# A change to a kernel

A Trainium2 kernel in Tile. Each change is traced through the code before it is run; then its result is given, and at the end why.

## The inputs

From the reference program:

~~~python
D_MODEL = 1024
BATCH = 1
SEQ = 512
DEPTH = 2
HEAD_DIM = 64
DSW_GROUPS = ((128, 1), (512, 4), (2048, 16))
DSW_HEADS_PER_GROUP = 4
DSW_HEADS = DSW_HEADS_PER_GROUP * len(DSW_GROUPS)
SB_HEADS = D_MODEL // (4 * HEAD_DIM)
W_A = DSW_HEADS * HEAD_DIM
W_B = SB_HEADS * HEAD_DIM
OUT_A = DSW_HEADS_PER_GROUP * HEAD_DIM
OUT_B = W_B
N_IN = 3 * W_A + 3 * W_B + 2 * D_MODEL
BLOCK = 128
D_FF = 2816
CONV_WIDTH = 3
RMS_EPS = 1e-6
N_MEM = 256
EPS = 1e-6
SC_WIDTH = D_MODEL // 2
SC_GROUPS = 8
CONV_K = 3
POOL_WIDTH = D_MODEL // 2
POOL_WINDOWS = (2, 4, 8, 16)
POOL_GROUP = POOL_WIDTH // len(POOL_WINDOWS)
EVEN_IN = 3 * SC_WIDTH + POOL_WIDTH
EVEN_MIX = SC_WIDTH + POOL_WIDTH
ML_HEADS = 4
ML_HEAD_DIM = 128
ML_WIDTH = ML_HEADS * ML_HEAD_DIM
ML_CHUNK = 64
MLA_HEADS = 8
QK_NOPE = 64
QK_ROPE = 32
V_DIM = 64
Q_LORA = 384
KV_LORA = 256
MLA_WIDTH = MLA_HEADS * V_DIM
Q_BLOCK = 128
ROPE_THETA = 10000.0
ODD_SPLIT = tuple(int(v) for v in np.cumsum(ODD_SIZES)[:-1])
def setup_inputs(seed=0):
    out = dict(first_inputs(seed))
    for name, value in second_inputs(seed + 1).items():
        if name != "x":
            out[name + "_2"] = value
    return out
def setup_inputs(seed=0):
    import zlib
    import numpy as np
    out = dict(_drawn_inputs(seed))
    spreads = {}
    factors = {'b_gate': 8.0,
     'conv_b': 4.266,
     'norm_xattn_g_2': 8.0,
     'mem_norm_g_2': 5.883,
     'od_q_norm_g_2': 8.0,
     'od_kv_norm_g_2': 8.0,
     'od_ml_norm_g_2': 3.228}
    for name, (base, spread) in spreads.items():
        noise = np.random.default_rng([zlib.crc32(name.encode()), seed]).standard_normal(out[name].shape)
        drawn = base * np.exp(spread * noise) if base else spread * noise
        out[name] = __import__('jax').numpy.asarray(drawn.astype(out[name].dtype))
    for name, factor in factors.items():
        out[name] = (out[name] * factor).astype(out[name].dtype)
    return out
~~~

## The kernel

This version passes the check below. Parts that the changes do not touch are left out, as marked.

~~~python
import concourse.bass as bass
import concourse.tile as tile
from concourse import mybir
F32 = mybir.dt.float32
F32R = mybir.dt.float32r
I32 = mybir.dt.int32
AF = mybir.ActivationFunctionType
ALU = mybir.AluOpType
AX = mybir.AxisListType
MUL, ADD, SUB, MAX = ALU.mult, ALU.add, ALU.subtract, ALU.max
P = 128
S = 512
# ... lines 13 to 29 left out
def dsl(start, n, step=1):
    return bass.ds(start, n, step=step)
class Ctx:
# ... lines 33 to 47 left out
    def t(self, name="t", dt=F32, shape=(P, S)):
        return self.pg.tile(list(shape), dt, tag="t", bufs=self.NT, name=self.nm(name))
    def ps(self, shape=(P, S)):
        return self.pps.tile(list(shape), F32, tag="ps", bufs=8, name=self.nm("ps"))
    def small(self, name, shape, dt=F32, bufs=4):
        n = 1
        for s in shape[1:]:
            n *= s
        tag = f"s{n}"
        return self.pg.tile(list(shape), dt, tag=tag, bufs=8, name=self.nm(name))
# ... lines 58 to 60 left out
        self.raw, self.hl, self.todo = {}, {}, []
# ... lines 62 to 65 left out
        t = self.pw.tile([P, 2048], F32, tag="raw", bufs=3, name=self.nm("raw"))
        n = c["kc"] * c["rc"]
        v = t[:, 0:n].rearrange("p (k c) -> p k c", k=c["kc"])
        for dst, src in c["dma"]:
            self.nc.sync.dma_start(v[dst], src)
        self.raw[i] = v
        self.loaded += 1
    def _start_split(self):
# ... lines 74 to 78 left out
        hi = self.pw.tile([P, 2048], F32R, tag="hi", bufs=2, name=self.nm("hi"))[:, 0:n].rearrange("p (k c) -> p k c", k=c["kc"])
        lo = self.pw.tile([P, 2048], F32R, tag="lo", bufs=2, name=self.nm("lo"))[:, 0:n].rearrange("p (k c) -> p k c", k=c["kc"])
        self.hl[i] = (hi, lo)
        nc, raw = self.nc, self.raw[i]
# ... lines 83 to 88 left out
        if c["split"] is None:
            kc = c["kc"]
            step = max(1, min(kc, 512 // c["rc"]))
# ... lines 92 to 98 left out
    def pump(self, npieces=None):
        if npieces is None:
            left, self.ticks = self.ticks, max(1, self.ticks - 1)
            if not self.todo and self.nsplit < min(len(self.chunks), self.cur + self.ahead):
                self._start_split()
            npieces = -(-len(self.todo) // max(1, left - 1))
        self._pieces(npieces)
        while self.loaded < min(len(self.chunks), self.nsplit - (1 if self.todo else 0) + 3):
            self._load()
# ... lines 108 to 117 left out
    ahead = 1
    ticks = 2
    def next(self, name, ticks=2):
        i = self.cur
        assert self.chunks[i]["name"] == name, (self.chunks[i]["name"], name)
        self.hl.pop(i - 2, None)
        self.ahead = 1
        while self.nsplit <= i or (self.nsplit == i + 1 and self.todo):
            self.pump(1)
        self.cur = i + 1
        self.ticks = ticks
        return self.hl.pop(i)
    def bg(self, gen):
        self.bgs.append(gen)
        return gen
    def step(self):
        for g in list(self.bgs):
            if g not in self.bgs:
                continue
            try:
                next(g)
            except StopIteration:
                if g in self.bgs:
                    self.bgs.remove(g)
    def finish(self, g):
        while g in self.bgs:
            try:
                next(g)
            except StopIteration:
                self.bgs.remove(g)
# ... lines 148 to 152 left out
    def tick(self, *evacs):
        self.pump()
        later, self.later = self.later, []
        for e in evacs:
            self.evac(e)
        for f in later:
            f()
        self.step()
        self.flush()
# ... lines 162 to 170 left out
    def mm3(self, out, wh, wl, xh, xl, first, last):
        mm = self.nc.tensor.matmul
        mm(out, lhsT=wh, rhs=xh, start=first, stop=False)
        mm(out, lhsT=wh, rhs=xl, start=False, stop=False)
        mm(out, lhsT=wl, rhs=xh, start=False, stop=last)
    def split(self, src, name, scale=None):
# ... lines 177 to 179 left out
        n = src.shape[-1]
        hv, lv = h[:, 0:n], l[:, 0:n]
        if scale is None:
            nc.scalar.activation(hv, src, AF.Copy)
            nc.vector.tensor_tensor(lv, src, hv.bitcast(F32), op=SUB)
        else:
            nc.scalar.activation(hv, src, AF.Copy, scale=scale)
            nc.vector.scalar_tensor_tensor(lv, src, scale, hv.bitcast(F32), op0=MUL, op1=SUB)
        return hv, lv
def slice_k(a, b):
    return (slice(None), slice(a, b), slice(None))
def chunk(name, dma, kc, rc, oc=None, split=None, zero=None):
    return dict(name=name, dma=dma, kc=kc, rc=rc, oc=oc or rc, split=split, zero=zero)
def wchunk(name, w, r0, kc, c0, nc_=256):
    src = w[r0:r0 + kc * P, c0:c0 + nc_].rearrange("(k p) c -> p k c", p=P)
    return chunk(name, [(slice_k(0, kc), src)], kc, nc_)
def make_plan(a):
    pl = []
    for l in range(2):
        w = a["w_in"][l]
        for nme, c0 in (("qb", 2304), ("kb", 2560), ("vb", 2816), ("q0", 0), ("k0", 768), ("q1", 256), ("k1", 1024),
                        ("q2", 512), ("k2", 1280), ("v0", 1536), ("v1", 1792), ("v2", 2048)):
            pl.append(wchunk(nme, w, 0, 8, c0))
# ... lines 203 to 214 left out
    al = slice(None)
    for l in range(2):
        if l == 0:
# ... lines 218 to 221 left out
            for i in range(2):
                for nme, c0 in (("gc", 512), ("xa", 1024), ("gbb", 0)):
                    pl.append(wchunk(nme, w, 0, 8, c0 + 256 * i))
                    if i == 0 and nme == "gc":
# ... lines 226 to 228 left out
        else:
# ... lines 230 to 233 left out
            sl = lambda a, n: (al, al, slice(a, a + n))
            pl.append(chunk("cg", [(sl(0, 128), wv[:, :, 2312:2440]), (sl(128, 8), wv[:, :, 2048:2056]), (sl(136, 32), wv[:, :, 2696:2728])],
                            8, 168, oc=256, zero=sl(128, 128),
                            split=[((al, slice(k, k + 4), slice(0, 128)),) * 2 for k in (0, 4)]
                            + [(sl(d0, n), sl(s0, n)) for d0, s0, n in ((128, 128, 4), (160, 132, 4), (192, 136, 32), (224, 152, 16), (240, 136, 16))]))
            for i in range(2):
                pl.append(wchunk("qm", w, 0, 8, 256 * i))
# ... lines 241 to 243 left out
                            for k in range(2) for s in range(2)]
            pl.append(ukv)
            for i in range(2):
                src = a["od_w_uq_2"][0][:, 384 * i:384 * i + 384].rearrange("(k p) c -> p k c", p=P)
                sp = [(lambda t, d0=d0, n=n: t.rearrange("p k (h c) -> p k h c", h=4)[:, :, :, d0:d0 + n],
# ... lines 249 to 255 stand in the diff
                pl.append(wchunk("oo", a["od_w_out_2"][0], 0, 8, 256 * i))
        for i in range(2):
            pl.append(wchunk("xq", a["xattn_wq_2"][l], 0, 8, 256 * i))
        pl += kvc[1][2 * l:2 * l + 2]
        for i in range(4):
# ... lines 261 to 273 left out
class Kern(Ctx):
    NT = 44
    def setup(self):
        nc, a, pc = self.nc, self.a, self.pc
        self.x = [pc.tile([P, S], F32, tag=f"x{j}", name=f"x{j}") for j in range(KT)]
# ... lines 279 to 282 left out
        raw = self.pw.tile([P, 2048], F32, tag="raw", bufs=3, name="raw0").rearrange("p (k c) -> p k c", k=KT)
        self.raw[0] = raw
        self.loaded = 1
        for j in range(KT):
            nc.sync.dma_start(self.x[j], a["xT"][j])
            if j % 2 == 0:
                dst, src = first[j // 2]
                nc.sync.dma_start(raw[dst], src)
# ... lines 291 to 299 left out
    def setup2(self):
# ... lines 301 to 304 left out
        nc.gpsimd.tensor_scalar(self.hbias, self.pcol("b_gate", 0, 32), 0.5, 0.0, op0=MUL, op1=ADD)
        self.gfm = pc.tile([P, KT], F32, tag="gfm", name="gfm")
        nc.gpsimd.tensor_tensor(self.gfm, self.pcol("norm_f", 0, 8), self.pcol("norm_mix_g_2", 0, 8), op=MUL)
    def pcol(self, name, i, n=1):
        c = PCOL[name] + i
        return self.prm[:, c:c + n]
    def norm_begin(self, gain, gain2=None):
        self.norm_ready = False
        self.ngain, self.ngain2 = gain, gain2
        self.xh, self.xl = [None] * KT, [None] * KT
        self.sqs = [[], []]
    def sumsq(self, src, slot, scale=None, apart=False, to=0, dve=False):
        nc = self.nc
        n = src.shape[-1]
        acc = self.sqs[slot]
        q = self.t("sq")[:, 0:n]
        if scale is None:
            nc.scalar.activation(q, src, AF.Square)
        else:
            nc.scalar.activation(q, src, AF.Square, scale=scale)
        if not acc or apart:
            acc.append(q)
        else:
            (nc.vector if dve else nc.gpsimd).tensor_tensor(acc[to], acc[to], q, op=ADD)
    def norm_tile(self, j):
        g = self.ngain(j)
        self.xh[j], self.xl[j] = self.split(self.x[j], "x", scale=g)
# ... lines 332 to 351 left out
        ps = self.ps()
# ... lines 353 to 360 left out
        ps = self.ps()
        for T in range(nt):
            self.nc.tensor.matmul(ps[:, T * P:(T + 1) * P], lhsT=r[:, T:T + 1].to_broadcast([P, P]), rhs=self.ident, start=True, stop=True)
        return ps[:, 0:nt * P]
    def norm_gen(self, perm=False, rows=True):
# ... lines 366 to 370 left out
        rcol = self.pc.tile([P, 8], F32, tag="rcol", bufs=2, name=self.nm("rcol"))
# ... lines 372 to 384 left out
        self.rcol = rcol
# ... lines 386 to 390 left out
    def unit(self, ps, hl, nt, ks, first=True, last=True, xs=None, k0=0):
        hi, lo = hl
        xh, xl = xs or (self.xh, self.xl)
# ... lines 394 to 396 left out
    def unit_tok(self, ps, hl, toks, xs=None, rhs=None):
        hi, lo = hl
        xh, xl = xs or (self.xh, self.xl)
        n = len(xh)
        for k in range(n):
            r = (slice(None), k, slice(None)) if rhs is None else None
            rh, rl = (hi[r], lo[r]) if rhs is None else rhs(k)
            self.mm3(ps, xh[k][:, toks], xl[k][:, toks], rh, rl, k == 0, k == n - 1)
    def late_pair(self, hl, early, late, xs=None, mid=None):
        p = (self.ps(), self.ps())
        for nt in range(2 if early else 0):
            self.unit(p[nt], hl, nt, early, last=False, xs=xs)
            self.tick()
        if mid is not None:
            self.bg(mid)
            next(mid)
# ... lines 413 to 416 left out
    def first_pair(self, hl, ev, gen):
        p = self.late_pair(hl, range(0, 6), (6, 7), mid=gen)
        self.tick(lambda: ev(0, p[0]), lambda: ev(1, p[1]))
    def pair(self, name, ev, xs=None, ks=range(8)):
        hl = self.next(name)
        for nt in range(2):
            p = self.ps()
            self.unit(p, hl, nt, list(ks), xs=xs)
            self.tick(lambda p=p, nt=nt: ev(nt, p))
    def x_add(self, j, ps, norm=True):
        self.nc.vector.tensor_tensor(self.x[j], ps, self.x[j], op=ADD)
        if norm:
            self.norm_tile(j)
    def mixer1(self, l):
        nc = self.nc
        va = [self.pv.tile([P, 4, 2, 3, 64], F32, tag="va", bufs=3, name=self.nm("va")) for _ in range(3)]
# ... lines 433 to 436 left out
        def ev_q(dst, key, scale, perm):
            def f(nt, ps):
# ... lines 439 to 445 left out
                if scale is None:
                    nc.vector.tensor_tensor(o, i, r, op=MUL)
                else:
                    nc.vector.scalar_tensor_tensor(o, i, scale, r, op0=MUL, op1=MUL)
            return f
        def v_chunk(name, dst, perm):
            hl = self.next(name, 4)
            for j in range(4):
                p = self.ps()
                self.unit_tok(p[:, 0:256], hl, dsl(j, P, 4) if perm else slice(j * P, (j + 1) * P))
                def ev(p=p, j=j):
                    o, i = dst[:, j], p[:, 0:256]
                    if dst is not vb:
                        o, i = o[:, :, dsl(0, 2, 2)], i.rearrange("p (a b c) -> p a b c", a=2, b=2)
                    c = 4 + j if perm else j
                    nc.scalar.activation(o, i, AF.Copy, scale=self.rcol[:, c:c + 1])
                self.tick(ev)
        if l == 0:
            p = self.late_pair(self.next("qb"), (), range(KT))
            ev = ev_q(qT, "b", 0.125, False)
            self.tick(lambda: ev(0, p[0]), lambda: ev(1, p[1]))
            self.first_pair(self.next("kb"), ev_q(kT, "b", None, False), self.norm_gen(perm=True))
        else:
            self.first_pair(self.next("qb"), ev_q(qT, "b", 0.125, False), self.norm_gen(perm=True))
# ... lines 470 to 473 left out
        gB = self.bg(self.mixer_b(qT, kT, vb, oB))
        st = dict(S={}, m={})
        gS = []
        for g in range(3):
            self.pair(f"q{g}", ev_q(qT, g, 0.125, g > 0))
            self.pair(f"k{g}", ev_q(kT, g, None, g > 0))
            gS.append(self.bg(self.mixer_a_scores(g, qT, kT, st)))
        v_chunk("v0", va[0], False)
        for g in gS:
            self.finish(g)
        gE = self.bg(self.mixer_a_exp(st))
# ... lines 485 to 491 stand in the diff
        def ev_g(dst):
            def f(nt, ps):
                t = self.t("g")
                c = 16 * l + (8 if dst is gb else 0) + len(dst)
                dst.append(t)
                nc.vector.tensor_tensor(t, ps, self.Rb, op=MUL)
                nc.scalar.activation(t, t, AF.Tanh, scale=0.5, bias=self.hbias[:, c:c + 1])
# ... lines 499 to 503 left out
        self.finish(gA)
        mh, ml = [], []
        for i in range(4):
            hl = self.next("br")
            for nt in range(2):
# ... lines 509 to 512 left out
                def ev(pa=pa, pb=pb, j=j):
                    nc.vector.scalar_tensor_tensor(gb[j], gb[j], 1.0, pb, op0=ADD, op1=MUL)
                    nc.vector.scalar_tensor_tensor(ga[j], ga[j], 1.0, pa, op0=ADD, op1=MUL)
                    nc.gpsimd.tensor_tensor(ga[j], ga[j], gb[j], op=ADD)
                    def sp():
                        h, lo = self.split(ga[j], "m", scale=0.5)
                        mh.append(h)
                        ml.append(lo)
                    self.later.append(sp)
                self.tick(ev)
        self.settle()
        self.norm_begin(lambda j: self.pcol("norm2", 8 * l + j))
        self.out_proj("wo", list(zip(mh, ml)))
    def mixer_b(self, qT, kT, vb, oB):
        nc = self.nc
        seg = {0: (0, 0, 512), 1: (1, 0, 384), 3: (1, 384, 128), 2: (2, 0, 256)}
        nc.scalar.preload_act_table_set("natural_log_exp_and_others")
        for hp in range(2):
            po = None
            for hh in range(2):
                h = 2 * hp + hh
                rs = slice(64 * hh, 64 * hh + 64)
                q, k = qT[("b", hp)], kT[("b", hp)]
                z = [self.ps() for _ in range(3)]
                sp = [self.t("sp") for _ in range(3)]
                wid = (512, 512, 256)
                for kt in (0, 1, 3, 2):
                    b, o, n = seg[kt]
                    nc.tensor.matmul(z[b][:, o:o + n], lhsT=k[rs, kt * P:(kt + 1) * P], rhs=q[rs, kt * P:S],
# ... lines 542 to 544 left out
                for b in range(3):
                    nc.scalar.activation(sp[b][:, 0:wid[b]], sp[b][:, 0:wid[b]], AF.Exp, scale=-1.0)
                for b in range(3):
                    nc.scalar.activation(sp[b][:, 0:wid[b]], sp[b][:, 0:wid[b]], AF.Ln, bias=1.0)
                yield
                for b in range(3):
                    nc.vector.scalar_tensor_tensor(sp[b][:, 0:wid[b]], z[b][:, 0:wid[b]], 0.0, sp[b][:, 0:wid[b]], op0=MAX, op1=ADD)
# ... lines 552 to 558 left out
                nc.gpsimd.tensor_tensor(a2[:, P:256], sg[2][:, P:256], sg[3], op=ADD)
                nc.gpsimd.tensor_copy(a1[:, 0:P], sg[1][:, 0:P])
                nc.gpsimd.tensor_tensor(a1[:, P:384], sg[1][:, P:384], a2, op=ADD)
                yield
                later = {0: a1, 1: a2, 2: sg[3]}
                at = [self.t("at") for _ in range(3)]
# ... lines 565 to 569 left out
                for b in range(3):
                    nc.scalar.activation(at[b][:, 0:wid[b]], z[b][:, 0:wid[b]], AF.Exp)
# ... lines 572 to 576 left out
                yield
                if po is None:
                    po = self.ps()
                for kt in range(4):
                    nc.tensor.matmul(po[rs, kt * P:S], lhsT=vb[:, kt, h * 64:(h + 1) * 64], rhs=ag[kt], start=(kt == 0), stop=(kt == 3))
                if hh == 1:
                    oB.append(self.split(po, "oB"))
    def mixer_a_scores(self, g, qT, kT, st):
        nc = self.nc
        m = self.small("m", [P, 4, 4, 2], bufs=3)
        st["m"][g] = m
# ... lines 588 to 591 left out
        for Ts, prev in jobs:
            n = len(Ts)
            w = n * 256
            for par in range(2):
                ps = self.ps()
                rs = slice(64 * par, 64 * par + 64)
# ... lines 598 to 602 left out
                s = self.t("S")
                for i, T in enumerate(Ts):
                    for hp in range(2):
                        st["S"][(g, T, prev, 2 * hp + par)] = s[:, (2 * i + hp) * P:(2 * i + hp + 1) * P]
                bias = self.bias[:, (g + 1 if g else prev), 256 * par:256 * par + 256]
                for i in range(n):
                    nc.vector.tensor_tensor(s[:, 256 * i:256 * i + 256], ps[:, 256 * i:256 * i + 256], bias, op=ADD)
                nc.vector.tensor_reduce(m[:, Ts[0]:Ts[0] + n, dsl(par, 2, 2), prev],
                                        s[:, 0:w].rearrange("p (t h k) -> p t h k", t=n, h=2), axis=AX.X, op=MAX)
            yield
    def mixer_a_exp(self, st):
        nc = self.nc
        m = st["m"]
        m0 = self.small("m0", [P, 4, 4])
        mp = self.small("mp", [P, 4, 4])
        nc.vector.tensor_tensor(m0, m[0][:, :, :, 0], m[0][:, :, :, 1], op=MAX)
        for T in range(4):
            nc.gpsimd.dma_start(mp[32 * T:32 * T + 32, :, :], m0[:, T, :])
        mq = self.small("mq", [P, 4, 4])
        nc.vector.tensor_tensor(mq, m[1][:, :, :, 0], m[2][:, :, :, 0], op=MAX)
        yield
        yield
        nc.vector.tensor_tensor(mq, mq, mp, op=MAX)
        nc.vector.tensor_scalar(mq, mq, -1.0, None, op0=MUL)
        mn = self.small("mn", [P, 4, 4])
        for T in range(4):
            nc.gpsimd.dma_start(mn[:, T, :], mq[32 * T:32 * T + 32, :, :])
        for n, key in enumerate(self.a_order):
            g, T, _ = key
# ... lines 632 to 638 stand in the diff
        nc = self.nc
        def normalize(hp, po):
            o = self.t("oA")
            rec = self.t("rec")
            for hh in range(2):
                a, b = slice(64 * hh, 64 * hh + 64), slice(64 - 64 * hh, 128 - 64 * hh)
                for c in (slice(0, 256), slice(256, 512)):
                    nc.vector.reciprocal(rec[a, c], po[hh][b, c])
                    yield
# ... lines 648 to 650 left out
        for hp in range(2):
# ... lines 652 to 654 left out
            def pv(items):
                for key, hh, pt in items:
                    g, T, pr = key
                    v = va[g][:, T - pr, hp].rearrange("p a c -> p (a c)")[:, 64 * hh:64 * hh + 128]
                    o = po[hh][:, T * P:(T + 1) * P] if g == 0 else po[hh][:, dsl(T, P, 4)]
                    nc.tensor.matmul(o, lhsT=v, rhs=pt, start=not started[hh], stop=False, skip_group_check=True)
                    started[hh] = True
# ... lines 662 to 667 stand in the diff
                    if not pk:
                        break
                    pt = self.ps()
                    for i, key in enumerate(pk):
                        for hh in range(2):
                            nc.tensor.transpose(pt[:, (2 * i + hh) * P:(2 * i + hh + 1) * P], st["S"][key + (2 * hp + hh,)], self.ident)
# ... lines 674 to 676 left out
                    for i, key in enumerate(pk):
                        for hh in range(2):
                            cur.append((key, hh, ts[:, (2 * i + hh) * P:(2 * i + hh + 1) * P]))
                pv(prev)
                prev = cur
                yield
            norms.append(self.bg(normalize(hp, po)))
        for g in norms:
            while g in self.bgs:
                yield
    def ffn(self, l, after, conv):
        nc = self.nc
        first = True
        for f0, f1 in FPARTS:
            end = f1 == FPARTS[-1][1]
            ah, al = [], []
            for f in range(f0, f1, 2):
                g = []
                def ev_a(nt, ps, f=f, g=g):
                    t = self.t("a")
                    nc.vector.tensor_tensor(t, ps, self.Rb, op=MUL)
                    if conv:
                        c = l * 66 + f + nt
                        y = self.t("y")
                        nc.scalar.activation(y, t, AF.Identity, scale=self.pcol("conv_w", c + 44), bias=self.pcol("conv_b", l * 22 + f + nt))
                        nc.vector.scalar_tensor_tensor(y[:, 1:S], t[:, 0:S - 1], self.pcol("conv_w", c + 22), y[:, 1:S], op0=MUL, op1=ADD)
                        nc.vector.scalar_tensor_tensor(y[:, 2:S], t[:, 0:S - 2], self.pcol("conv_w", c), y[:, 2:S], op0=MUL, op1=ADD)
# ... lines 704 to 714 left out
                if first:
                    self.first_pair(self.next("fa"), ev_a, self.norm_gen())
# ... lines 717 to 723 left out
            def add(j, p):
                self.x_add(j, p, norm=(end and after[1]))
                if end and not after[1]:
                    after[2](j)
            for i in range(4):
                hl = self.next("fd")
                if i == 0:
# ... lines 731 to 733 left out
                    self.step()
                    continue
                for nt in range(2):
                    p = self.ps()
                    self.unit(p, hl, nt, ks, xs=(ah, al))
                    self.pump()
                    add(2 * i + nt, p)
                    self.step()
# ... lines 742 to 744 left out
        for _ in range(6):
# ... lines 746 to 755 left out
        ps = self.rows(r, 2)
# ... lines 757 to 801 left out
    def even(self):
# ... lines 803 to 807 left out
        cat = [None] * 8
# ... lines 809 to 848 left out
        for i in range(2):
# ... lines 850 to 872 left out
            if i == 0:
                def scale():
                    for j in range(KT):
                        nc.vector.scalar_tensor_tensor(self.x[j], self.x[j], self.pcol("norm_f", j), self.Rf, op0=MUL, op1=MUL)
                        if j % 2:
                            yield
# ... lines 879 to 883 left out
    def out_proj(self, name, cat, ks=range(8), late=2):
        xs = ([c[0] for c in cat], [c[1] for c in cat])
        ks = list(ks)
        for i in range(4):
            hl = self.next(name)
            if i == 0:
                p = self.late_pair(hl, ks[:-late], ks[-late:], xs=xs)
                for nt in range(2):
                    self.x_add(nt, p[nt])
                self.step()
                continue
            for nt in range(2):
                p = self.ps()
                self.unit(p, hl, nt, ks, xs=xs)
                self.pump()
                self.x_add(2 * i + nt, p)
                self.step()
    def xattn(self, l):
# ... lines 902 to 907 left out
        A, B = {}, {}
        def scores(h):
            pm = self.small("xm", [P, 4])
            sm = self.small("xm", [P, 4])
# ... lines 912 to 919 left out
            for T in range(4):
                c = slice((T % 2) * 256, (T % 2) * 256 + 256)
                nc.scalar.activation(s[T // 2][:, c], ps[T // 2][:, c], AF.Exp, bias=pm[:, T:T + 1], scale=self.rcol[:, T:T + 1],
                                     accum_out=sm[:, T:T + 1])
            A[h] = s, sm
        def weights(h):
            s, sm = A[h]
# ... lines 927 to 930 left out
        def turn(h):
            s, _ = A.pop(h)
# ... lines 933 to 942 left out
        def values(h):
            pt = B.pop(h)
# ... lines 945 to 948 left out
        def heads():
            done = 0
            for i in range(9):
                while i < 4 and i not in q:
                    yield
                while done < min(i - 2, ok[0], 4):
# ... lines 955 to 964 left out
                yield
        def ev(i):
            def f(nt, ps):
                t = self.t("xq")
                nc.scalar.activation(t, ps, AF.Copy, scale=128 ** -0.5)
                q[2 * i + nt] = t
            return f
        nc.scalar.preload_act_table_set("exp_and_others")
        p = self.late_pair(self.next("xq"), range(0, 6), (6, 7), mid=self.norm_gen(rows=False))
        self.step()
        assert self.norm_ready
        self.tick(lambda: ev(0)(0, p[0]), lambda: ev(0)(1, p[1]))
        g = self.bg(heads())
        self.pair("xq", ev(1))
        self.finish(gs)
# ... lines 980 to 983 left out
        self.finish(g)
        self.norm_begin(lambda j: self.pcol("norm_ffn_g_2", 8 * l + j))
        self.out_proj("xo", out, range(4), late=1)
    def rope_table(self):
        nc = self.nc
        pi = self.t("pi", I32)
        nc.gpsimd.dma_start(pi, self.a["pos"].broadcast_to([P, S]))
        c = lambda i: self.cst[:, C_ROPE + i:C_ROPE + i + 1]
        ang, n, r = self.t("ang"), self.t("n"), self.t("r")
        yield
        nc.vector.tensor_copy(ang, pi)
        yield
        nc.vector.tensor_scalar(ang, ang, c(0), None, op0=MUL)
        yield
        nc.vector.tensor_scalar(n, ang, 0.15915494309189535, 12582912.0, op0=MUL, op1=ADD)
        nc.vector.tensor_scalar(n, n, -12582912.0, None, op0=ADD)
        for part in (6.28125, 0.0019340515136718750, 1.25566566566703841e-06):
            yield
            nc.vector.scalar_tensor_tensor(ang, n, -part, ang, op0=MUL, op1=ADD)
        yield
        nc.scalar.activation(r, ang, AF.Abs)
        nc.vector.tensor_scalar(r, r, -1.0, 1.5707963267948966, op0=MUL, op1=ADD)
        self.rope = self.pc.tile([P, S], F32, tag="rope", name="rope")
        nc.gpsimd.memset(self.rope[0:64], 1.0)
        yield
        nc.scalar.activation(self.rope[64:96], r[64:96], AF.Sin)
        nc.scalar.activation(self.rope[96:128], ang[96:128], AF.Sin)
        yield
        nc.vector.tensor_scalar(self.rope[96:128], self.rope[96:128], c(1)[96:128], None, op0=MUL)
# ... lines 1013 to 1018 stand in the diff
        def ev_c(dst, base, gname, key):
            def f(nt, ps):
                t = self.t("c")
                nc.vector.tensor_tensor(t, ps, self.Rb, op=MUL)
                dst[base + nt] = self.split(t, "c", scale=self.pcol(gname, base + nt))
# ... lines 1024 to 1027 left out
        self.first_pair(self.next("ckv"), ev_c(ckv_s, 0, "od_kv_norm_g_2", "kv"), self.norm_gen())
        self.pair("cq0", ev_c(cq_s, 0, "od_q_norm_g_2", "q"))
        hl = self.next("cg")
        p = self.ps()
        self.unit(p, hl, 0, range(8))
        self.tick(lambda p=p: ev_c(cq_s, 2, "od_q_norm_g_2", "q")(0, p))
# ... lines 1034 to 1039 left out
        self.tick(ev_gk)
        rr = {}
        def norms():
# ... lines 1043 to 1048 left out
            yield
# ... lines 1050 to 1053 left out
            yield
# ... lines 1055 to 1058 left out
            yield
# ... lines 1060 to 1063 left out
        gn = self.bg(norms())
        qm, km = {}, {}
        def ev_m(dst, i, scale):
            def f(nt, ps):
                t = self.t("qm")
                dst[2 * i + nt] = t
                nc.vector.scalar_tensor_tensor(t, ps, scale, self.Rb, op0=MUL, op1=MUL)
            return f
        for i in range(2):
            self.pair("qm", ev_m(qm, i, 1.0))
        self.finish(gn)
        g4 = {}
        gg = self.bg(self.mlstm_gates(gt, g4))
        hl = self.next("ukv", 8)
        xs = ([c[0] for c in ckv_s], [c[1] for c in ckv_s])
        mv = pv.tile([P, 2064], F32, tag="big", bufs=2, name="mv")[:, 0:2048].rearrange("p (t c) -> p t c", t=4)
        for i in range(4):
            p = self.ps()
            for k in range(2):
                self.mm3(p, hl[0][:, k, i * P:(i + 1) * P], hl[1][:, k, i * P:(i + 1) * P], xs[0][k], xs[1][k], k == 0, k == 1)
# ... lines 1084 to 1088 left out
            self.tick()
        for T in range(4):
            p = self.ps()
            for k in range(2):
                tk = slice(T * P, (T + 1) * P)
                self.mm3(p, xs[0][k][:, tk], xs[1][k][:, tk], hl[0][:, k, 512:1024], hl[1][:, k, 512:1024], k == 0, k == 1)
            nc.scalar.activation(mv[:, T], p, AF.Copy, scale=rr["kc"][:, T:T + 1])
            self.tick()
        ha = [None] * 4
        gm = None
        for i in range(2):
            hl = self.next("uq", 4)
            for hh in range(4):
                h = 4 * i + hh
                p = self.ps()
                self.unit(p, hl, hh, range(3), xs=([c[0] for c in cq_s], [c[1] for c in cq_s]))
                t = self.t("qT")
                qT[h] = t
                nc.vector.tensor_tensor(t, p, rr["q"], op=MUL)
                self.tick()
# ... lines 1109 to 1116 stand in the diff
                p = self.ps()
                self.unit_tok(p[:, 0:256], hl, slice(T * P, (T + 1) * P))
                def ev(p=p, T=T, i=i):
# ... lines 1120 to 1150 stand in the diff
        kseg = {0: (0, 0, 512), 1: (1, 0, 384), 3: (1, 384, 128), 2: (2, 0, 256)}
        wid = (512, 256, 512)
        kwid = (512, 512, 256)
        Ps, PTs, po = {}, {}, {}
        def s1(h):
            z = [self.ps() for _ in range(3)]
            mx = self.small("mx", [P, 4], bufs=8)
            sm = self.small("mx", [P, 4], bufs=8)
            pr = [self.t("P") for _ in range(3)]
            for T in range(4):
                b, o, n = qseg[T]
                nc.tensor.matmul(z[b][:, o:o + n], lhsT=qT[h][:, T * P:(T + 1) * P], rhs=kT[h][:, 0:n], start=True, stop=True)
            for T in range(4):
                b, o, n = qseg[T]
                dg = z[b][:, o + n - P:o + n]
                nc.vector.tensor_tensor(dg, dg, self.caus, op=ADD)
                nc.vector.tensor_reduce(mx[:, T:T + 1], z[b][:, o:o + n], axis=AX.X, op=MAX)
# ... lines 1168 to 1182 stand in the diff
                for kt in range(4):
                    b, o, n = kseg[kt]
                    if b != bank:
                        continue
                    for T in range(kt, 4):
                        qb, qo, _ = qseg[T]
                        nc.tensor.transpose(p[:, o + (T - kt) * P:o + (T - kt + 1) * P], pr[qb][:, qo + kt * P:qo + (kt + 1) * P], self.ident)
                t = self.t("PT")
                nc.scalar.copy(t[:, 0:kwid[bank]], p[:, 0:kwid[bank]])
                pts.append(t)
            PTs[h] = pts
        def s3(h):
            pts = PTs.pop(h)
            rs = slice(64 * (h % 2), 64 * (h % 2) + 64)
            if h % 2 == 0:
                po[0] = self.ps()
            for kt in range(4):
                b, o, n = kseg[kt]
# ... lines 1201 to 1213 stand in the diff
        f = gt[32:36]
        al = self.prm
        gb = lambda r: self.prm[r, PCOL["gate_bias"]:PCOL["gate_bias"] + 1]
        iv = self.t("iv")[0:4]
        nc.vector.tensor_scalar(iv, gt[0:4], gb(slice(0, 4)), None, op0=ADD)
        ft = self.t("ft")
        lf = self.t("lf")[0:4]
        fv = ft[32:36]
        nc.vector.tensor_scalar(fv, f, gb(slice(32, 36)), None, op0=ADD)
        e = self.t("fe")[32:36]
        nc.scalar.activation(e, fv, AF.Abs)
        nc.scalar.activation(e, e, AF.Exp, scale=-1.0)
# ... lines 1226 to 1249 stand in the diff
            for T in range(4):
                nc.tensor.transpose(p[:, (4 * i + T) * 4:(4 * i + T) * 4 + 4], r[:, T * P:(T + 1) * P], self.ident[0:4, 0:4])
# ... lines 1252 to 1258 stand in the diff
        cols, Mv = g4["cols"], g4["M"]
        SW, NM, H = {}, {}, {}
        def s1(h):
            pm = self.ps()
            nc.tensor.matmul(pm, lhsT=self.ident[0:4, h:h + 1].to_broadcast([4, P]), rhs=Mv, start=True, stop=True)
            w = [self.t("w") for _ in range(3)]
            for kt in range(4):
                b, o, n = seg[kt]
                nc.scalar.activation(w[b][:, o:o + n], pm[:, kt * P:S], AF.Exp, scale=-1.0, bias=cols[:, 0, kt, h:h + 1])
                d = w[b][:, o:o + P]
                nc.gpsimd.affine_select(out=d, in_=d, pattern=[[1, P]], compare_op=ALU.is_ge, fill=0.0, base=0, channel_multiplier=-1)
            for bank in range(3):
                z = self.ps()
                for kt in range(4):
                    b, o, n = seg[kt]
                    if b == bank:
                        nc.tensor.matmul(z[:, o:o + n], lhsT=km[h][:, kt * P:(kt + 1) * P], rhs=qm[h][:, kt * P:S], start=True, stop=True)
                nc.vector.tensor_tensor(w[bank][:, 0:wid[bank]], z[:, 0:wid[bank]], w[bank][:, 0:wid[bank]], op=MUL)
            SW[h] = w
        def s2(h):
            w = SW.pop(h)
            num = [self.ps(), self.ps()]
            for T in range(4):
                o_ = num[T // 2][:, (T % 2) * 129:(T % 2) * 129 + 129]
                for kt in range(T + 1):
                    b, o, n = seg[kt]
                    nc.tensor.matmul(o_, lhsT=w[b][:, o + (T - kt) * P:o + (T - kt + 1) * P], rhs=vm[:, kt, h, :],
                                     start=(kt == 0), stop=(kt == T))
# ... lines 1287 to 1293 stand in the diff
            o = self.t("hm")
            for T in range(4):
                nc.vector.scalar_tensor_tensor(o[:, T * P:(T + 1) * P], num[T // 2][:, (T % 2) * 129:(T % 2) * 129 + 128],
                                               den[:, T:T + 1], so[T][:, h * P:(h + 1) * P], op0=MUL, op1=MUL)
            q = self.t("hq")
            nc.scalar.activation(q, o, AF.Square)
# ... lines 1300 to 1324 stand in the diff
        self.nc.scalar.activation(self.x[j], self.x[j], AF.Copy, scale=self.pcol("final_norm_g_2", j))
    def final(self):
        nc = self.nc
        v = self.colsum(self.sqs[0], 4, False, D)
        r = self.rsqrt(v, 4)
        ps = self.rows(r, 4)
# ... lines 1331 to 1339 left out
    def program(self, stop=99):
# ... lines 1341 to 1343 left out
        self.norm_begin(lambda j: self.pcol("norm1", j))
        for j in range(KT):
            self.xh[j], self.xl[j] = self.split(self.x[j], "x", scale=self.ngain(j))
            if j % 2 == 0:
                self._pieces(1)
        for j in range(KT):
            if j == 4:
                self.ahead = 2
                self._pieces(4)
                self.ahead = 1
            self.sumsq(self.x[j], 0, apart=(j == 1), to=j % 2, dve=j % 2)
        sq = self.sqs[0]
        self.nc.vector.tensor_tensor(sq[0], sq[0], sq.pop(), op=ADD)
        self.setup2()
        with tc.tile_pool(name="v1", bufs=1) as self.pv:
            self.bias = self.pv.tile([P, 4, S], F32, tag="bias", name="bias")
            nc.gpsimd.dma_start(self.bias, self.a["bias"])
            self.mixer1(0)
            self.ffn(0, (lambda: self.norm_begin(lambda j: self.pcol("norm1", 8 + j)), True, None), conv=True)
# ... lines 1363 to 1365 left out
        with tc.tile_pool(name="v2", bufs=1) as self.pv:
            gm = self.bg(self.mem_norm())
            self.ffn(1, (lambda: self.norm_begin(lambda j: self.gfm[:, j:j + 1], lambda j: self.pcol("norm_f", j)), True, None), conv=True)
            self.finish(gm)
# ... lines 1370 to 1377 left out
            gr = self.bg(self.rope_table())
            self.ffn(0, (lambda: self.norm_begin(lambda j: self.pcol("norm_mix_g_2", 8 + j)), True, None), conv=False)
            self.finish(gr)
# ... lines 1381 to 1393 left out
def body(tc, a, stop=99):
    from contextlib import ExitStack
# ... lines 1396 to 1457 left out
~~~

## The check

Each version is built for the chip and then run in the instruction-level simulator with its race detector on. The run must end, and the outputs must be finite and agree with the reference within bounds. A version can fail by a data race, a semaphore race, a deadlock, NaN or inf, wrong values, a read of memory that it has not written, or a refusal by the build. The simulator fills memory that was never written with NaN and refuses most reads of bytes that still belong to an earlier tile. Tile gives a tile its slot at its first write; tiles of one tag take their slots in the order in which the code first writes them, while other ready work may be reordered; a deadlock over slots is found when the kernel is built. The race detector takes semaphore waits and drains, with what follows from them, as order. Queue order serves between TensorE's matmuls and transposes, except in the row-tile case below; on another engine it does not order a compute instruction's write after an earlier compute instruction's read, whatever the distance. It also counts as data races, when nothing orders them, two engines on one PSUM bank and 32-partition quadrant, reads included; two matmuls from different row tiles of one tiling mode into one bank and quadrant; and two Pool instructions in which different Q7 cores both read or both write the same 16 partitions, the cores being counted from each operand's start partition. A wait on an engine's compute instruction covers its earlier compute instructions. Most reads of SBUF or PSUM bytes last written under another tensor's name are refused, padding included.

## Change 1, to the kernel above

~~~diff
--- before.py
+++ after.py
@@ -249,7 +249,7 @@
                        lambda t, s0=s0, n=n: t.rearrange("p k (h c) -> p k h c", h=4)[:, :, :, s0:s0 + n])
                       for d0, s0, n in ((0, 0, 96), (96, 80, 16), (112, 64, 16))]
                 pl.append(chunk("uq", [(slice_k(0, 3), src)], 3, 384, oc=512, split=sp))
-            for nme, c0 in (("km", 512), ("vm", 1024), ("om", 1536)):
+            for nme, c0 in (("om", 1536), ("km", 512), ("vm", 1024)):
                 for i in range(2):
                     pl.append(wchunk(nme, w, 0, 8, c0 + 256 * i))
             for i in range(4):
@@ -485,7 +485,6 @@
         v_chunk("v1", va[1], True)
         v_chunk("v2", va[2], True)
         self.finish(gB)
-        self.finish(gE)
         oA = [None] * 2
         gA = self.bg(self.mixer_a(va, st, oA))
         ga, gb = [], []
@@ -632,7 +631,8 @@
             for h in range(4):
                 s = st["S"][key + (h,)]
                 nc.scalar.activation(s, s, AF.Exp, bias=(mn if g == 0 else mq)[:, T, h:h + 1])
-            if n % 3 == 2:
+            st["n"] = n + 1
+            if n % 2:
                 yield
     a_order = [(g, T, 0) for g in (1, 2) for T in range(4)] + [(0, T, 0) for T in range(4)] + [(0, T, 1) for T in range(1, 4)]
     def mixer_a(self, va, st, oA):
@@ -662,6 +662,8 @@
             keys = list(self.a_order)
             while keys or prev:
                 cur = []
+                while st.get("n", 0) < min(len(self.a_order), len(self.a_order) - len(keys) + 4):
+                    yield
                 for _ in range(2):
                     pk = keys[:2]
                     keys = keys[2:]
@@ -1013,6 +1015,7 @@
     def odd(self):
         nc = self.nc
         pv = self.pv
+        nc.scalar.preload_act_table_set("natural_log_exp_and_others")
         ckv_s, cq_s = [None] * 2, [None] * 3
         sq = {"kv": [], "q": []}
         kT, qT = [None] * 8, [None] * 8
@@ -1109,8 +1112,28 @@
         gm = self.bg(self.mla(qT, kT, mv, ha))
         vm = pv.tile([P, 2064], F32, tag="big", bufs=2, name="vm").rearrange("p (t h c) -> p t h c", t=4, h=4)
         nc.gpsimd.memset(vm[:, :, :, 128:129], 1.0)
+        hm = [None] * 4
+        so = []
+        nc.scalar.preload_act_table_set("exp_and_others")
+        rh = self.small("rh", [P, 4])
+        nc.vector.tensor_scalar(rh, self.rcol[:, 0:4], 0.5, None, op0=MUL)
+        for i in range(2):
+            hl = self.next("om", 4)
+            for T in range(4):
+                p = self.ps()
+                self.unit_tok(p[:, 0:256], hl, slice(T * P, (T + 1) * P))
+                def ev(p=p, T=T, i=i):
+                    if i == 0:
+                        so.append(self.t("so"))
+                    v = so[T][:, 256 * i:256 * i + 256]
+                    nc.scalar.activation(v, p[:, 0:256], AF.Tanh, scale=rh[:, T:T + 1])
+                    nc.gpsimd.tensor_scalar(v, v, 1.0, 1.0, op0=MUL, op1=ADD)
+                self.tick(ev)
         for i in range(2):
             self.pair("km", ev_m(km, i, 128 ** -0.5))
+        self.finish(gg)
+        nv = [0]
+        gl = self.bg(self.mlstm(qm, km, vm, g4, so, hm, nv))
         for i in range(2):
             hl = self.next("vm", 4)
             for T in range(4):
@@ -1120,31 +1143,49 @@
                     nc.scalar.activation(vm[:, T, 2 * i:2 * i + 2, 0:128], p[:, 0:256].rearrange("p (h c) -> p h c", h=2), AF.Copy,
                                          scale=self.rcol[:, T:T + 1])
                 self.tick(ev)
-        self.finish(gg)
-        hm = [None] * 4
-        so = {}
-        gl = self.bg(self.mlstm(qm, km, vm, g4, so, hm))
-        nr = self.small("nr", [P, 4])
-        nc.vector.tensor_scalar(nr, self.rcol[:, 0:4], -1.0, None, op0=MUL)
-        for i in range(2):
-            hl = self.next("om", 4)
-            for T in range(4):
-                p = self.ps()
-                self.unit_tok(p[:, 0:256], hl, slice(T * P, (T + 1) * P))
-                def ev(p=p, T=T, i=i):
-                    if i == 0:
-                        so[T] = self.t("so")
-                    v = so[T][:, 256 * i:256 * i + 256]
-                    nc.scalar.activation(v, p[:, 0:256], AF.Exp, scale=nr[:, T:T + 1])
-                    nc.gpsimd.tensor_scalar(v, v, 1.0, 1.0, op0=MUL, op1=ADD)
-                    nc.vector.reciprocal(v, v)
-                self.tick(ev)
-            so["n"] = 2 * i + 2
+            nv[0] = 2 * i + 2
         self.finish(gm)
+        self.norm_begin(lambda j: self.pcol("norm_xattn_g_2", 8 + j))
+        order = [("ha", j) for j in range(4)] + [("hm", j) for j in range(4)]
+        where = {"ha": (ha, 4), "hm": (hm, 0)}
+        tile_of = lambda n: where[order[n][0]][0][order[n][1]]
+        row = [where[a][1] + b for a, b in order]
+        hls, p = [], []
+        def part(c, nt, ns):
+            ps = p[2 * c + nt]
+            for n in ns:
+                xh, xl = tile_of(n)
+                w = (slice(None), row[n], slice(nt * P, nt * P + P))
+                self.mm3(ps, hls[c][0][w], hls[c][1][w], xh, xl, n == 0, n == 7)
+        for c in range(2):
+            hls.append(self.next("oo", 4))
+            for nt in range(2):
+                p.append(self.ps())
+                part(c, nt, range(4))
+                self.tick()
+        while hm[1] is None:
+            self.step()
+        for c in range(2):
+            for nt in range(2):
+                part(c, nt, (4, 5))
+                self.step()
         self.finish(gl)
-        cat = hm + ha
-        self.norm_begin(lambda j: self.pcol("norm_xattn_g_2", 8 + j))
-        self.out_proj("oo", cat, (4, 5, 6, 7, 0, 1, 2, 3))
+        for c in range(2):
+            for nt in range(2):
+                part(c, nt, (6, 7))
+                self.pump()
+                self.x_add(2 * c + nt, p[2 * c + nt])
+        for c in range(2, 4):
+            hl = self.next("oo")
+            for nt in range(2):
+                ps = self.ps()
+                for n in range(8):
+                    xh, xl = tile_of(n)
+                    w = (slice(None), row[n], slice(nt * P, nt * P + P))
+                    self.mm3(ps, hl[0][w], hl[1][w], xh, xl, n == 0, n == 7)
+                self.pump()
+                self.x_add(2 * c + nt, ps)
+                self.step()
     def mla(self, qT, kT, mv, ha):
         nc = self.nc
         qseg = {0: (0, 0, 128), 2: (0, 128, 384), 1: (1, 0, 256), 3: (2, 0, 512)}
@@ -1168,15 +1209,16 @@
             nc.vector.tensor_scalar(mx, mx, -1.0, None, op0=MUL)
             for T in range(4):
                 b, o, n = qseg[T]
-                nc.scalar.activation(pr[b][:, o:o + n], z[b][:, o:o + n], AF.Exp, bias=mx[:, T:T + 1])
-                nc.vector.tensor_reduce(sm[:, T:T + 1], pr[b][:, o:o + n], axis=AX.X, op=ADD)
+                nc.scalar.activation(pr[b][:, o:o + n], z[b][:, o:o + n], AF.Exp, bias=mx[:, T:T + 1], accum_out=sm[:, T:T + 1])
+            Ps[h] = pr, sm
+        def weigh(h):
+            pr, sm = Ps[h]
             nc.vector.reciprocal(sm, sm)
             for T in range(4):
                 b, o, n = qseg[T]
                 nc.vector.tensor_scalar(pr[b][:, o:o + n], pr[b][:, o:o + n], sm[:, T:T + 1], None, op0=MUL)
-            Ps[h] = pr
         def s2(h):
-            pr = Ps.pop(h)
+            pr, _ = Ps.pop(h)
             pts = []
             for bank in range(3):
                 p = self.ps()
@@ -1201,13 +1243,15 @@
                 nc.tensor.matmul(po[0][rs, kt * P:S], lhsT=mv[:, kt, h * 64:(h + 1) * 64], rhs=pts[b][:, o:o + n], start=(kt == 0), stop=(kt == 3))
             if h % 2 == 1:
                 ha[h // 2] = self.split(po[0], "ha")
-        for i in range(10):
-            if i >= 2:
-                s3(i - 2)
-            if 1 <= i <= 8:
-                s2(i - 1)
+        for i in range(11):
+            if i >= 3:
+                s3(i - 3)
+            if 2 <= i <= 9:
+                s2(i - 2)
             if i < 8:
                 s1(i)
+            if 1 <= i <= 8:
+                weigh(i - 1)
             yield
     def mlstm_gates(self, gt, out):
         nc = self.nc
@@ -1226,24 +1270,19 @@
         nc.scalar.activation(e, e, AF.Ln, bias=1.0)
         nc.vector.scalar_tensor_tensor(lf, fv, 0.0, e, op0=ALU.min, op1=SUB)
         yield
-        def scan(src, op, eng):
-            cur, k = src, 1
-            while k < S:
-                n = self.t("scan")[0:4]
-                nc.gpsimd.tensor_copy(n[:, 0:k], cur[:, 0:k])
-                eng.tensor_tensor(n[:, k:S], cur[:, k:S], cur[:, 0:S - k], op=op)
-                cur, k = n, 2 * k
-                yield
-            return cur
-        F = yield from scan(lf, ADD, nc.gpsimd)
+        one = self.t("one")[0:4]
+        nc.gpsimd.memset(one, 1.0)
+        F = self.t("F")[0:4]
+        nc.vector.tensor_tensor_scan(F, one, lf, 0.0, op0=MUL, op1=ADD)
         av = self.t("av")[0:4]
         nc.vector.tensor_tensor(av, iv, F, op=SUB)
-        M = yield from scan(av, MAX, nc.vector)
+        yield
         Mv = self.t("Mv")[0:4]
-        nc.vector.tensor_scalar(Mv, M, 0.0, None, op0=MAX)
+        nc.vector.tensor_tensor_scan(Mv, one, av, 0.0, op0=MUL, op1=MAX)
         en = self.t("en")[0:4]
         nc.vector.tensor_tensor(en, F, Mv, op=ADD)
         nc.scalar.activation(en, en, AF.Exp, scale=-1.0)
+        nc.gpsimd.tensor_scalar(en, en, 2.0, 0.0, op0=MUL, op1=ADD)
         yield
         p = self.ps()
         for i, r in enumerate((av, en)):
@@ -1252,7 +1291,7 @@
         cols = self.pc.tile([P, 2, 4, 4], F32, tag="mcols", name="mcols")
         nc.vector.tensor_copy(cols.rearrange("p a t h -> p (a t h)"), p[:, 0:32])
         out["cols"], out["M"] = cols, Mv
-    def mlstm(self, qm, km, vm, g4, so, hm):
+    def mlstm(self, qm, km, vm, g4, so, hm, nv):
         nc = self.nc
         seg = {0: (0, 0, 512), 1: (1, 0, 384), 3: (1, 384, 128), 2: (2, 0, 256)}
         wid = (512, 512, 256)
@@ -1287,7 +1326,7 @@
             den = self.small("den", [P, 4], bufs=8)
             for t2 in range(2):
                 d = num[t2][:, dsl(128, 2, 129)]
-                nc.vector.tensor_copy(den[:, 2 * t2:2 * t2 + 2], d)
+                nc.vector.tensor_scalar(den[:, 2 * t2:2 * t2 + 2], d, 2.0, None, op0=MUL)
             nc.vector.scalar_tensor_tensor(den, den, -1.0, den, op0=MUL, op1=MAX)
             nc.vector.tensor_tensor(den, den, cols[:, 1, :, h], op=MAX)
             nc.vector.reciprocal(den, den)
@@ -1300,25 +1339,32 @@
             ms = self.small("ms", [P, 4], bufs=8)
             nc.vector.tensor_reduce(ms, q.rearrange("p (t c) -> p t c", t=4), axis=AX.X, op=ADD)
             nc.vector.tensor_scalar(ms, ms, 1.0 / 128, EPS, op0=MUL, op1=ADD)
+            H[h] = o, ms
+        def scale(h):
+            o, ms = H[h]
             r = self.rsqrt(ms, 4)
             for T in range(4):
                 nc.vector.tensor_scalar(o[:, T * P:(T + 1) * P], o[:, T * P:(T + 1) * P], r[:, T:T + 1], None, op0=MUL)
-            H[h] = o
         def s3(h):
-            o = H.pop(h)
+            o, _ = H.pop(h)
             p = self.ps()
             for T in range(4):
                 nc.tensor.transpose(p[:, T * P:(T + 1) * P], o[:, T * P:(T + 1) * P], self.ident)
             hm[h] = self.split(p, "hm", scale=self.pcol("od_ml_norm_g_2", h))
-        for i in range(7):
-            if i < 4:
-                s1(i)
-            if 2 <= i <= 5:
-                while so.get("n", 0) <= i - 2:
-                    yield
-                s2(i - 2)
-            if i >= 3:
-                s3(i - 3)
+        n1 = n2 = n3 = n4 = 0
+        while n4 < 4:
+            if n4 < n3:
+                s3(n4)
+                n4 += 1
+            if n2 < min(n1, nv[0]):
+                s2(n2)
+                n2 += 1
+            if n1 < 4:
+                s1(n1)
+                n1 += 1
+            if n3 < n2:
+                scale(n3)
+                n3 += 1
             yield
     def final_tile(self, j):
         self.sumsq(self.x[j], 0, apart=(j == KT - 1))
~~~

### Trace

1. The diff, in order.
- Plan: the `om` chunks move ahead of `km` and `vm`.
- `mixer1`: `self.finish(gE)` is removed.
- `mixer_a_exp`: writes `st["n"]` and yields every second key. `mixer_a` polls `st["n"]`.
- `odd`: a table preload. The `om` stage moves ahead of `km`, with Tanh and `rh` (tag `s4`). `gl` starts before `vm`, paced by `nv`. `out_proj` is replaced by four PSUM tiles held together and two `hi`/`lo` chunks held together.
- `mla`: `accum_out`, `weigh`, 11 trips (tags `t`, `s4`).
- `mlstm_gates`: two `tensor_tensor_scan`, tile `one`, `en` doubled.
- `mlstm`: `den` doubled, `scale` separated, counter-driven loop.

2. Chunk order. `next` asserts the name. `odd` asks for `qm`, `ukv`, `uq`, then `om`, `km`, `vm`, `oo`. The tuple `("om", 1536), ("km", 512), ("vm", 1024)` is emitted with two chunks each, and every column offset stays with its name. The assertion holds.

3. Can `finish(gA)` spin for ever, since it advances only `gA`? `gE` needs ten `next` calls: two bare yields, then pairs (0,1) to (12,13), then key 14 and the end. `v1` and `v2` give 8 ticks, which leaves n = 12. The gates make tiles indexed by `len(dst)` up to 8 per list; their loop is left out, but at least two further ticks are implied. In `step`, `gE` stands before `gA`, so n = 14 and then 15 follow at once. `finish(gA)` meets n = 15.

4. Does `mixer_a` read a score before its exponential? One trip takes 2 x 2 keys. The first trip waits for n >= 4, the second 8, the third 12, the last min(15, 16) = 15. The counter is set after all four heads of a key are emitted, so the transposes follow those writes in code and Tile orders them. With `hp` = 1, n is already 15. `st` is new in each `mixer1` call.

5. Gates. `tensor_tensor_scan(F, one, lf, 0.0, MUL, ADD)` gives state = 1*state + lf, the running sum. The second gives max(state, av) from 0, which equals the old running max clamped at 0. `one` is written by `memset` over the same [0:4] rows. Both SBUF inputs of each scan start at partition 0. The Trainium skill's Vector page says that inputs in different quadrants can hang the chip; here they share one.

6. Numbers of the output gate. `v` = tanh(z/2) + 1 = 2*sigmoid(z), with `rh` = rcol/2. `den` becomes 2d, its absolute value is taken, and the max is with `cols[:, 1]`, which is 2*en after the Pool multiply. The result num*2s/(2*den) is unchanged. The multiply comes before the transposes that form `cols`.

7. `mla` for h = 0: i=0 `s1`, i=1 `weigh`, i=2 `s2`, i=3 `s3`. Last, h = 7: i=7, 8, 9, 10. In a middle trip, i=5: `s3(2)`, `s2(3)`, `s1(5)`, `weigh(4)`; `s2(3)` uses the tile weighed at i=4. `accum_out` fills all four columns of `sm` before `reciprocal`; `xattn` reads an uncleared accumulator column in the same form. At most two `sm`, one `mx` and `rh` overlap in `s4`, under 8.

8. Does the deeper `mla` overflow tag `t` (44)? Suppose qT and kT all lie in `t` (kT's allocation is left out). Third `om` tick: x splits 16, `qm` 4, qT/kT 12, `Mv` 1, `so` 3, P/PT 9 = 45. That seems to exceed 44.

9. Correction to step 8 by the version known to pass: under the same assumption its second `km` tick holds 16 + 4 + 14 + 2 `km` + 6 P/PT, plus F, av and two scan tiles, = 46. Since it builds, the count takes in tiles that are not held at once. If kT is outside `t`, the new third tick is 39. Fewer gate tiles offset the three extra P tiles.

10. The other `t` peak: the fourth `vm` tick, during `s1(3)`. x 16, `so` 4, ha 8, `Mv` 1, `w` 12, last qm and km 2 = 43. `gm` has ended by then: `om` and `km` give 12 ticks, and it needs 11 trips and the end. With `nv` = 2, `s2(0)` frees three `w` before it writes `o` and `hq`. This fits, with one slot spare on the printed lines.

11. `vm` readiness. `nv[0] = 2` is set after the four ticks of i=0, which evacuate heads 0 and 1 for all kt; 4 follows after heads 2 and 3. The ones column is written by the earlier `memset`. `finish(gg)` precedes `gl`, so `cols` and `M` exist. All `so` halves are written before `gl` starts.

12. The `mlstm` loop: every counter is bounded by its predecessor, and `nv` is 4 before `while hm[1] is None`. Each `step` advances `gl`, so the loop ends. `s3(n4)` needs n4 < n3, so scaling comes first.

13. PSUM in the `oo` stage: four held tiles, plus at most `num` 2 or one transpose tile per step, = 6 of 8. Each output has its own bank, and `first` appears only at n == 0, so interleaving clears nobody's bits. Rows: ha uses 4 to 7, hm 0 to 3, matching the old `hm + ha`. `finish(gm)` precedes the ha reads, and n = 4 and 5 come after `hm[1]`.

14. The suspicious place: `hi` and `lo` have 2 slots. The ticks of c = 1 start splitting the third `oo` chunk (nsplit < cur + 1), so its first write stands in code before the later reads of `hls[0]`. Is there a cycle? The third split waits for release of chunk 0, which needs `part(0, nt, (6, 7))`. Those need `hm[2]` and `hm[3]`, made from `t`, `ps` and `s4` tiles, none of which reads the third chunk or waits for a slot behind it. Slot order binds only within a tag, and other ready work may pass. The third chunk is first read after those parts, so no cycle forms. The next `pump` calls finish its pieces and do not start the fourth, since nsplit equals cur + 1.

15. `norm_begin` now precedes `finish(gl)`. It replaces `xh`/`xl` after the last `vm` read, and `mlstm` takes its square directly rather than through `sqs`.

16. Weighing: no data or semaphore race is visible, since the accesses of the changed lines go through Tile tiles and the inputs of their matmuls and transposes all start at partition 0, so no two row tiles meet in a bank. Arithmetic agrees, and first reads follow writes. The riskiest access is the third `oo` split; it is closed because `part(c, nt, (6, 7))` depends on nothing behind it. What remains is the tag `t` margin with hidden allocations. The forecast is that the version will pass.

Verdict before the run: it passes the check (chance of passing: 77 in 100).

### Result

The version deadlocked.

~~~text
DeadlockException: Deadlock detected!
Tile hi2353_17110 (needed by I-17112, InstActivation from kernel.py::86) is waiting for a slot of tag 'hi' of pool 'w' (bufs=2); all of that tag's slots are held by hi2296_16757, hi2327_16971.
Tile raw2359_17172 (needed by I-17173, InstDMACopy from kernel.py::70) is waiting for a slot of tag 'raw' of pool 'w' (bufs=3); all of that tag's slots are held by raw2279_16657, raw2321_16920, raw2351_17095.
If the tiles on a line above must be live at the same time, raise bufs= for their tag or give some of them another tag.
  line 1500, in kernel: with tile.TileContext(nc) as tc:
~~~

## Trying a fix

Step 14 found the place but wrongly cleared it. `hi2296_16757` and `hi2327_16971` are the two `oo` chunks in `hls`; `hi2353_17110` is the third, split from the first c = 1 tick, and `raw2359_17172` waits behind that split. The `hm[3]` split on ScalarE likely stands in code behind I-17112. The message names no connecting edge.

~~~diff
--- before.py
+++ after.py
@@ -1160,4 +1160,5 @@
         for c in range(2):
             hls.append(self.next("oo", 4))
+            self.ahead = 1 - c
             for nt in range(2):
                 p.append(self.ps())
@@ -1171,8 +1172,10 @@
                 self.step()
         self.finish(gl)
+        self.ahead = 1
         for c in range(2):
             for nt in range(2):
                 part(c, nt, (6, 7))
-                self.pump()
+                if c or nt:
+                    self.pump()
                 self.x_add(2 * c + nt, p[2 * c + nt])
         for c in range(2, 4):
~~~

With `self.ahead` at 0 the c = 1 ticks start no split, since `nsplit` equals `cur`. The first pump after `finish(gl)` now follows both last reads of chunk 0, so the third chunk's first write stands behind every read that frees its slot. Chunk 1 keeps the other slot until its own parts, and the fourth split still starts only at c = 2. The remaining risks are a narrow margin in tag `t` and a value or race fault that the build error hid. Chance of passing: 77 in 100.

The patched version passed the check.

The build ends and the check passes, which confirms that moving the third `oo` split behind the last reads of chunk 0 removes the deadlock; the patched version was not run on a chip. Which edge joined the stalled activation to `hm[3]` stays unshown. The patch cures the fault and keeps the new `oo` order, giving up the split prefetched in the c = 1 ticks. No run tested `if c or nt:` alone. The lines of `_start_split` and `_pieces` that issue the split are left out; that its stalled write is an activation at `kernel.py::86` comes from the message alone.

## Why change 1 failed

The rule comes from the message and the code: where `tc.manual_schedule()` fixes the engines' order, as in this kernel, a tile's first write must not precede the reads that free its slot when those reads need work behind it. After the second `next("oo", 4)`, counted from the first `oo` chunk, `cur` = 2 and `nsplit` = 2, so 2 < `cur + ahead` = 3 lets `_start_split` run. Before the change, `out_proj` emitted all reads of a chunk before the split that takes its slot.

On a chip. The build stops while the instructions are being ordered, so no program exists and nothing reaches a chip.

The trace in hindsight. Step 14 went wrong. It found the exact place and the early first write, then closed it with "other ready work may pass" and "Slot order binds only within a tag". It asked which tiles feed `hm`, but not which engine: `self.split` of `hm` has an `nc.scalar.activation`, and the stalled write is an activation too. That such work would be moved ahead was assumed; that it was held back is the likely link, which no message names.

Running the `mlstm` counters would have shown the order in the code: vm ticks 1 to 4 give s1(0..3), tick 5 s2(0), tick 6 s3(0) and s2(1), tick 7 s3(1), tick 8 nothing. The `oo` ticks give s2(2), then s3(2) and s2(3), then s3(3), in the same tick as the new split and after it. Step 14 rightly says that the parts need `hm[2]` and `hm[3]`, but only `hm[3]` was still to come behind the split.

Step 13's "`num` 2 or one transpose tile per step" is off: the second `oo` tick runs s3(2) and s2(3) in one step, three tiles, though with only two held tiles, so its bound of 6 of 8 stands. Step 16 repeats the false closure.

To carry over. When a change holds every slot of a tag that a prefetch fills, check that the prefetch does not emit the next tile's first write before the reads that free its slot where those reads need work that stands behind that write, as on the writer's engine. Under `tc.manual_schedule()`, as here, do not count on reordering to break that cycle.
